# A change to a kernel

A Trainium2 kernel in raw Bass. Each change is traced through the code before it is run; then its result is given, and at the end why.

## The inputs

From the reference program:

~~~python
D_MODEL = 1024
BATCH = 1
SEQ = 128
DEPTH = 1
DEC_BATCH = 1
DEC_SEQ = 512
PAST_LEN = 128
GRID_W = 64
HEAD_DIM = 64
N_HEADS = D_MODEL // 128
N_KV_HEADS = N_HEADS // 4
KV_GROUP = N_HEADS // N_KV_HEADS
ATTN_CH = N_HEADS * HEAD_DIM
KV_CH = N_KV_HEADS * HEAD_DIM
CONV_CH = D_MODEL // 2
CONV_WIDTH = 31
POOL_WINDOWS = (2, 4, 8, 16)
POOL_GROUPS = 4
POOL_CH = D_MODEL // 2
POOL_GROUP_CH = POOL_CH // POOL_GROUPS
FOURIER_HEADS = 4
FOURIER_CH = D_MODEL // 2
FOURIER_HEAD_CH = FOURIER_CH // FOURIER_HEADS
MIX_WIDTH = ATTN_CH + CONV_CH + POOL_CH + FOURIER_CH
IN_COLS = ATTN_CH + 2 * KV_CH + 2 * CONV_CH + POOL_CH + FOURIER_CH
N_EXPERT_GROUPS = 4
EXPERTS_PER_GROUP = 4
N_EXPERTS = N_EXPERT_GROUPS * EXPERTS_PER_GROUP
TOP_K_IN_GROUP = 2
EXPERT_FF = D_MODEL // 4
ROPE_THETA = 10000.0
ROPE_PAIRS_PER_AXIS = HEAD_DIM // 4
Q_BLOCK = 128
EPS = 1e-6
N_MOD = 6
kernel_name = 'hybrid_flow_prefix_trunk_step'
~~~

The reference program's inputs, by name, type and shape:

~~~text
x_prompt: float32 [1, 128, 1024]
x_sample: float32 [1, 512, 1024]
cache_k: float32 [1, 1, 128, 2, 64]
cache_v: float32 [1, 1, 128, 2, 64]
c: float32 [1, 1024]
c_ctx: float32 [1024]
w_ada: float32 [1, 1024, 6144]
b_ada: float32 [1, 6144]
norm_mix: float32 [1, 1024]
norm_ffn: float32 [1, 1024]
w_in: float32 [1, 1024, 2816]
w_out: float32 [1, 2048, 1024]
q_norm: float32 [1, 64]
k_norm: float32 [1, 64]
conv_w: float32 [1, 31, 512]
conv_b: float32 [1, 512]
conv_ln_g: float32 [1, 512]
conv_ln_b: float32 [1, 512]
pool_w: float32 [1, 4, 128, 128]
pool_scale: float32 [1, 512]
router_group_w: float32 [1, 1024, 4]
router_group_b: float32 [1, 4]
router_expert_w: float32 [1, 1024, 16]
router_expert_b: float32 [1, 16]
moe_w_gate: float32 [1, 16, 1024, 256]
moe_w_up: float32 [1, 16, 1024, 256]
moe_w_down: float32 [1, 16, 256, 1024]
final_norm: float32 [1024]
~~~

## The kernel

This version passes the check below. Parts that the changes do not touch are left out, as marked.

~~~python
from contextlib import ExitStack
import numpy as np
import concourse.bass as bass
from concourse import mybir
P = 128
D = 1024
KB = D // P
N_LAT, N_CTX = 512, 128
TOK = N_LAT + N_CTX
TT = TOK // P
LT = N_LAT // P
HEADS, KV, HD = 8, 2, 64
GRP = HEADS // KV
QKV = (HEADS + 2 * KV) * HD
TAPS = 31
HALF = TAPS // 2
CU = HALF + N_LAT + HALF + N_CTX + HALF
CY = N_LAT + HALF + N_CTX
# ... lines 19 to 22 left out
CHUNK = 2048
NRAW = 4
# ... lines 25 to 29 left out
N_WIN = len(W_IN)
# ... lines 31 to 34 left out
C_ID, C_DCH, C_DPR, C_EDGE, N_CST = 0, 128, 384, 640, 768
R_U, R_TID, R_TRASH, R_E, R_IOTA, R_SUM, N_RT = 0, 128, 133, 136, 152, 168, 188
N_OV = 10
NTILE = NE + N_OV
Q1 = NE // 2
SETS = 3
def build(nc, x_prompt, x_sample, cache_k, cache_v, c, c_ctx, w_ada, b_ada, norm_mix, norm_ffn, w_in, w_out,
# ... lines 42 to 47 left out
    MUL, ADD, SUB = ALU.mult, ALU.add, ALU.subtract
    STREAM = [("ada", n) for n in range(6)] + [("w_in", 0), ("ada", 6), ("ada", 7), ("w_in", 1)]
# ... lines 50 to 54 left out
    WO_SLOT = [raw_of % NRAW for raw_of in (STREAM.index(("w_in", N_WIN - 2)), STREAM.index(("dft", 0)), STREAM.index(("dft", 1)), STREAM.index(("w_in", N_WIN - 1)))]
    ATT_SLOT = WO_SLOT[3]
    RAW = 16512
    HL = RAW + 32768
    XT = HL + 32768
    R1 = XT + 20480
    R2 = R1 + 40960
    L = R2 + 40960
    SM = L + 40960
    place = [SM]
    def at(name, shape, off, dt=f32):
        return nc.alloc_sbuf_tensor_at(name, [P] + shape, dt, offset=off)
# ... lines 67 to 74 left out
    raw = [at(f"raw{s}", [CHUNK], RAW + 8192 * s) for s in range(NRAW)]
    w_hi = [at(f"w_hi{s}", [CHUNK], HL + 16384 * s, f32r) for s in range(2)]
    w_lo = [at(f"w_lo{s}", [CHUNK], HL + 16384 * s + 8192, f32r) for s in range(2)]
    x = at("x", [TT, D], XT)
    hT = at("hT", [KB, 2, TOK], R1, f32r)
    xs = at("xs", [TT, D], L)
    xn = at("xn", [KB, TOK], R2)
    hf = [at(f"hf{s}", [TOK], R2 + 26912 + 2560 * s) for s in range(2)]
    a1q = at("a1q", [512], R2 + 32032)
    rows1 = at("rows1", [P], L + 35552)
    rows2 = at("rows2", [P], L + 36064)
    pool_u = at("pool_u", [4, PU], R2)
    pool_t = [at(f"pool_t{s}", [PU], R2 + 10624 + 2656 * s) for s in range(2)]
    cu = at("cu", [4, CU], R2 + 15936)
    cy = at("cy", [4, CY], R2 + 26912)
    gate_s = [at("gate_s0", [TOK], R2 + 37408), at("gate_s1", [TOK], L + 37888)]
    qkv = at("qkv", [TT, QKV], L)
    fu = at("fu", [TT, 512], L + 15360)
    qk_gain = at("qk_gain", [10 * HD], L + 25600)
    rope = at("rope", [LT, 2, HD // 2], L + 28160)
    qsq = [at(f"qsq{t}", [10 * HD], L + 15360 + 2560 * t if t < 4 else L + 29184) for t in range(TT)]
    cst = at("cst", [N_CST], L + 31744)
    pool_wt = at("pool_wt", [4, P], HL + 12288)
    fpq = at("fpq", [4, 2, TOK], R1)
    arow = at("arow", [2, 512], RAW + 8192 * ATT_SLOT)
    brow = at("brow", [2, 512], RAW + 8192 * ATT_SLOT + 4096)
    frow = at("frow", [512], RAW + 8192 * WO_SLOT[0])
    zc = [at(f"zc{b}", [TOK], L + 2560 * b) for b in range(4)]
# ... lines 103 to 108 stand in the diff
    kB = at("kB", [KV, 6 * P], HL + 18432, f32r)
    ks = [at(f"ks{s}", [2, KV, 2, HD], HL + 24576 + 2048 * s, f32r) for s in range(2)]
    ck, cv = at("ck", [KV * HD], HL + 31744), at("cv", [KV * HD], HL + 32256)
    v1 = at("v1", [6, KV, 3, HD], L + 15360)
    qs = [at(f"qs{s}", [LT, 2, HD], L + 24576 + 2048 * s, f32r) for s in range(3)]
    qc = at("qc", [HEADS, 2, HD], L + 30720, f32r)
    qT = [at(f"qT{s}", [N_LAT], o, f32r) for s, o in enumerate((L + 34816, L + 36864, L + 38912, RAW + 8192 * ATT_SLOT))]
    qT2 = [at(f"qT2{s}", [N_LAT], HL + 24576 + 2048 * s, f32r) for s in range(2)]
    pb = [at(f"pb{s}", [N_LAT], o) for s, o in enumerate([HL + 12288 + 2048 * n for n in range(3)] + [RAW + 8192 * ATT_SLOT + 2048 * n for n in (1, 2, 3)])]
    cx, dn = at("cx", [N_LAT], HL + 28672), at("dn", [N_LAT], HL + 30720)
    g2t = at("g2t", [2, D], L)
    fint = at("fint", [D], L + 8192)
    gain2t = at("gain2t", [2, D], L + 12288)
    sh2t = at("sh2t", [2, D], L + 20480)
    g1t = at("g1t", [2, D], L + 28672)
    wr = at("wr", [KB, 20], L + 36864)
    rt = at("rt", [N_RT], L + 37504)
    rbias = at("rbias", [20], L + 38272)
    wrc, shp = at("wrc", [KB, 2, 32], L + 38368), at("shp", [2, KB, 20], L + 4096)
    lgT = at("lgT", [TOK], L + 5376)
    h2k = [at(f"h2k{t}", [D], o) for t, o in enumerate((RAW + 8192, HL + 16384, HL + 20480, HL + 24576, HL + 28672))]
    x2T = at("x2T", [KB, TOK], RAW + 12288)
    sq_out = [at(f"sq_out{s}", [512], L + 2048 * s) for s in range(2)]
    rp = [R2 + 32768]
    def rsmall(name, shape, dt=f32):
        n = 4
        for s in shape:
            n *= s
        t = at(name, shape, rp[0], dt)
        rp[0] += n + (-n) % 32
        assert rp[0] <= R2 + 40960
# ... lines 140 to 154 left out
    M_SLOT = [R1 + 8192 * n for n in range(5)] + [R2 + 8192 * n for n in range(4)]
# ... lines 156 to 172 left out
    yo = [at(f"yo{s}", [D], R2 + 4096 * s) for s in range(2)]
    ysq = [at(f"ysq{s}", [D], R2 + 8192 + 4096 * s) for s in range(2)]
    ident, ones = small("ident", [P]), small("ones", [P])
    vec, tapw = small("vec", [N_ROWS]), small("tapw", [TAPS * 4])
# ... lines 177 to 188 left out
    def pair(n, w=TOK):
        return PS[:, 1024 * n:1024 * n + w]
# ... lines 191 to 202 left out
    dve_chain, pool_chain = sems("dve_chain pool_chain")
# ... lines 204 to 207 left out
    hi_made, lo_made, win_used, cleared, unit_ps, unit_out, glu_made, conv_made = sems(
        "hi_made lo_made win_used cleared unit_ps unit_out glu_made conv_made")
    qk_sq, qk_var, qk_rsraw, qk_made, pooled_made, arow_step, rows_sent = sems(
        "qk_sq qk_var qk_rsraw qk_made pooled_made arow_step rows_sent")
    sums_ps, mean_read, csq_made, fpq_ps, fpq_made, lnv_made, ln_raw, ln_app, silu_z, cmix_hi, cmix_lo = sems(
        "sums_ps mean_read csq_made fpq_ps fpq_made lnv_made ln_raw ln_app silu_z cmix_hi cmix_lo")
# ... lines 214 to 217 left out
    rd_made, cn_made, am_hi, am_lo = sems("rd_made cn_made am_hi am_lo")
    wo_hi, wo_lo, wo_used, mo_ps, x2_made = sems(
        "wo_hi wo_lo wo_used mo_ps x2_made")
    h2_made, x2T_ps, x2T_made, lg_ps, wrc_step = sems("h2_made x2T_ps x2T_made lg_ps wrc_step")
    gsub_made, gexp_made, A_made, rank_ps, slots_made, hot_made, idx_ps, idx_made, np_made, iota_in = sems(
        "gsub_made gexp_made A_made rank_ps slots_made hot_made idx_ps idx_made np_made iota_in")
    m_in = [sem(f"m_in{n}") for n in range(3 * SETS)]
    hid_made = [sem(f"hid_made{s}") for s in range(SETS)]
    xg_in = [sem(f"xg_in{q}") for q in range(2)]
    y_sent = [sem(f"y_sent{q}") for q in range(2)]
    g_hi, u_hi, gu_split, dh_made, dl_made, xt_ps, xt_hi, xt_lo, gu_ps, sg_made, ht_ps, ht_hi, ht_lo, dn_ps, ys_made, idxc_made = sems(
        "g_hi u_hi gu_split dh_made dl_made xt_ps xt_hi xt_lo gu_ps sg_made ht_ps ht_hi ht_lo dn_ps ys_made idxc_made")
    ya_in = [sem(f"ya_in{t}") for t in range(TT)]
    ya_scaled, y_made, x3_made, yo_made = sems("ya_scaled y_made x3_made yo_made")
    wa = w_ada[0].rearrange("(k p) n -> p k n", p=P)
    wi = w_in[0].rearrange("(k p) n -> p k n", p=P)
    wo = w_out[0].rearrange("(k p) n -> p k n", p=P)
    w_g = moe_w_gate[0].rearrange("e (p k) n -> p e k n", p=P)
    w_u = moe_w_up[0].rearrange("e (p k) n -> p e k n", p=P)
    w_d = moe_w_down[0].rearrange("e (f p) n -> p e f n", p=P)
    y_slots = y_rows.rearrange("(p s) n -> p s n", s=NTILE)
    vector_rows = ((ROW_C, c.rearrange("a (r p) -> (a r) p", p=P)),
                   (ROW_C + 8, c_ctx.rearrange("(r p) -> r p", p=P)),
                   (ROW_NMIX, norm_mix.rearrange("a (r p) -> (a r) p", p=P)),
                   (ROW_NFFN, norm_ffn.rearrange("a (r p) -> (a r) p", p=P)),
                   (ROW_FIN, final_norm.rearrange("(r p) -> r p", p=P)),
                   (ROW_BADA, b_ada.rearrange("a (r p) -> (a r) p", p=P)),
                   (ROW_CB, conv_b.rearrange("a (r p) -> (a r) p", p=P)),
                   (ROW_LG, conv_ln_g.rearrange("a (r p) -> (a r) p", p=P)),
# ... lines 247 to 253 stand in the diff
    def wo_count(i):
        s = WO_SLOT[i % NRAW]
        return s, 16 * (len(range(s, len(STREAM), NRAW)) + i // NRAW + 1)
    def wait_raw(eng, what, i):
        s, v = raw_count(STREAM.index((what, i))) if what != "w_out" else wo_count(i)
        eng.wait_ge(raw_in[s], v)
        return raw[s]
    UNITS_OF = [0 if k0 + nk < KB else 2 if what in WIDE else TT for k0, nk, _, _, what, _ in W_IN]
    FIRST_UNIT = [sum(UNITS_OF[:j]) for j in range(N_WIN)]
    N_UNITS = sum(UNITS_OF)
    UNIT_BANK = [0, 2, 4, 0] + [2, 3, 4, 5, 0] + [1, 2, 3, 4, 5] + [0, 2, 4, 0, 2, 4, 0, 2] + [4, 5, 0, 1, 2]
    UNIT_BANKS = [{b, b + 1} if n < 4 or 14 <= n < 22 else {b} for n, b in enumerate(UNIT_BANK)]
    UNIT_WAIT = [max([v + 1 for v in range(u) if UNIT_BANKS[u] & UNIT_BANKS[v]], default=0) for u in range(N_UNITS)]
    def unit_of(what, blk):
        j = [n for n in range(N_WIN) if W_IN[n][4] == what and UNITS_OF[n] and blk - W_IN[n][5] in range(UNITS_OF[n])][0]
        return FIRST_UNIT[j] + blk - W_IN[j][5]
    def wait_lo(eng, j):
        eng.wait_ge(lo_made, j + 1)
    def mixrow(k):
        return mix1[:, k] if k < 4 else mix2[:, k] if k < 8 else mix2[:, k - 8] if k < 12 else mix1[:, k - 8]
    def raw_set(i):
        return i % SETS if isinstance(i, int) else NE % SETS
    def hi_set(i):
        return i % 2 if isinstance(i, int) else 0
    def xt_set(i):
        return i % 2 if isinstance(i, int) else 0
    def set_count(i):
# ... lines 281 to 302 left out
    def _(sp):
        def chunk(n, src, k):
            s = n % NRAW
            sp.dma_start(raw[s][:, :].rearrange("p (k n) -> p k n", k=k), src).then_inc(raw_in[s], 16)
# ... lines 307 to 316 left out
        def w_out_chunk(i):
            n, cc, s = i // 4, WO_PART[i % 4], WO_SLOT[i % 4]
            if i >= NRAW:
                sp.wait_ge(wo_lo, i - NRAW + 1)
            sp.dma_start(raw[s][:, :].rearrange("p (k n) -> p k n", k=4), wo[:, 4 * cc:4 * cc + 4, n * 512:(n + 1) * 512]).then_inc(raw_in[s], 16)
        for row, src in vector_rows[0:6]:
            sp.dma_start(rows1[row:row + src.shape[0], :], src).then_inc(rows_in, 16)
# ... lines 324 to 361 left out
        row = mod_rows.rearrange("c (v n) -> c v n", v=4)
        for cnd in range(2):
            sp.dma_start(g1t[:, cnd, :], row[cnd, 0].partition_broadcast(P)).then_inc(g1_in, 16)
# ... lines 365 to 367 left out
        for cnd in range(2):
            sp.dma_start(sh2t[:, cnd, :], row[cnd, 1].partition_broadcast(P)).then_inc(tiles_in, 16)
            sp.dma_start(gain2t[:, cnd, :], row[cnd, 2].partition_broadcast(P)).then_inc(tiles_in, 16)
# ... lines 371 to 387 left out
        for cnd in range(2):
            sp.dma_start(g2t[:, cnd, :], row[cnd, 3].partition_broadcast(P)).then_inc(g1_in, 16)
# ... lines 390 to 417 left out
    def _(pe):
# ... lines 419 to 422 left out
        pe.transpose(bank(5, 128, 128 + 4 * TAPS), rows2[0:4 * TAPS, :], idc[0:4 * TAPS, 0:4 * TAPS]).then_inc(rowsT, 1)
        def transposes():
            for k in range(KB):
# ... lines 426 to 429 left out
                for t in range(TT):
                    tr = pe.transpose(pair(k % 3)[:, t * P:(t + 1) * P], xs[:, t, k * P:(k + 1) * P], idc)
                tr.then_inc(xT_ps, 1)
        def ada_chunk(n):
# ... lines 434 to 438 left out
            for j in range(4):
                mm = pe.matmul(bank(7 if n // KB == 1 else 6)[32 * j:32 * j + 2, :], condT[:, k, :], w[:, 512 * j:512 * (j + 1)], start=(k == 0), stop=(k == KB - 1))
            mm.then_inc(ada_used, 1)
# ... lines 442 to 456 left out
        for j, (k0, nk, _, cols, what, _) in enumerate(W_IN):
            wait_lo(pe, j)
            hi = w_hi[j % 2][:, :].rearrange("p (k n) -> p k n", k=nk)
            lo = w_lo[j % 2][:, :].rearrange("p (k n) -> p k n", k=nk)
            ends = k0 + nk == KB
            for v in range(2 if what in WIDE else TT):
                u = FIRST_UNIT[j] + v
                if UNIT_WAIT[u] and k0 == 0:
                    pe.wait_ge(unit_out, UNIT_WAIT[u])
                for k in range(nk):
                    first, last = k0 + k == 0, k0 + k == KB - 1
                    if u == 0:
                        pe.wait_ge(hlo_made, k + 1)
                    if what in WIDE:
                        out = halves(UNIT_BANK[u] // 2)
                        wh, wl = hi[:, k, v * P:(v + 1) * P], lo[:, k, v * P:(v + 1) * P]
                        for c in range(2):
                            tok = slice(c * TOK // 2, (c + 1) * TOK // 2)
                            pe.matmul(out[:, c], wh, hT[:, k, 0, tok], start=first, stop=False)
                            pe.matmul(out[:, c], wh, hT[:, k, 1, tok], start=False, stop=False)
                        for c in range(2):
                            tok = slice(c * TOK // 2, (c + 1) * TOK // 2)
                            mm = pe.matmul(out[:, c], wl, hT[:, k, 0, tok], start=False, stop=last)
                    else:
                        tok = slice(v * P, (v + 1) * P)
                        out = bank(UNIT_BANK[u], 0, cols)
                        mm = split_mm(out, hT[:, k0 + k, 0, tok], hT[:, k0 + k, 1, tok], hi[:, k, :], lo[:, k, :], first, last)
                if ends:
                    mm.then_inc(unit_ps, 1)
            if not ends:
                mm.then_inc(win_used, 1)
# ... lines 488 to 497 stand in the diff
        def keys_T(kt):
            if kt == 0:
                pe.wait_ge(arow_step, 3)
            pe.wait_ge(klo_made, kt + 1)
            if kt >= 2:
                pe.wait_ge(kT_made, kt - 1)
            for n in range(4):
                hl, j = n // 2, n % 2
                tr = pe.transpose(bank(6 + kt % 2, n * P, (n + 1) * P), ks[kt % 2][:, hl, j, :, :].rearrange("p a d -> p (a d)").bitcast(f32), ident[:, :])
            tr.then_inc(kT_ps, 1)
        for n in range(8):
            h, part = n // 2, n % 2
            if n >= 3:
                pe.wait_ge(fpq_made, n - 2)
            out = pair((1 + n) % 3)
            for t in range(LT):
                half = raw[raw_count(STREAM.index(("dft", t // 2)))[0]][:, t % 2 * 1024 + part * 512:t % 2 * 1024 + (part + 1) * 512]
                pe.matmul(out[:, 0:N_LAT], fu[:, t, h * P:(h + 1) * P], half, start=(t == 0), stop=(t == LT - 1))
            pe.matmul(out[:, N_LAT:TOK], fu[:, LT, h * P:(h + 1) * P], cst[:, C_DPR + part * P:C_DPR + (part + 1) * P],
                      start=True, stop=True).then_inc(fpq_ps, 1)
            if n == 0:
                pe.wait_ge(arow_step, 1)
                for g in range(2):
                    for b in range(4):
                        tr = pe.transpose(bank(6 + g, b * P, (b + 1) * P), arow[:, g, b * P:(b + 1) * P], ident[:, :])
                tr.then_inc(arow_step, 1)
            if n >= 2:
                keys_T(n - 2)
        for h in range(4):
# ... lines 527 to 529 left out
            out = pair(h % 3)
            for a, b in ((0, N_LAT), (N_LAT, TOK)):
                pe.matmul(out[:, a:b], cst[:, C_DCH:C_DCH + P], fpq[:, h, 0, a:b], start=True, stop=False)
                mm = pe.matmul(out[:, a:b], cst[:, C_DCH + P:C_DCH + 2 * P], fpq[:, h, 1, a:b], start=False, stop=True)
            mm.then_inc(fm_ps, 1)
        pe.wait_ge(poolw_in, 16)
        pe.wait_ge(pooled_made, 1)
        for g in range(4):
# ... lines 538 to 541 left out
            out = pair(PM_PAIR[g])
# ... lines 543 to 553 left out
        def scores(u, t):
# ... lines 555 to 558 left out
            if u < HEADS:
# ... lines 560 to 563 left out
                mm = pe.matmul(bank(n % 2), q, kH[:, g, 0:512], start=True, stop=True)
            else:
                g = u - HEADS
                for j in range(GRP):
                    mm = pe.matmul(bank(n % 2, j * P, (j + 1) * P), qT[u % 4][:, j * P:(j + 1) * P], kH[:, g, 640:768], start=True, stop=True)
            mm.then_inc(s_ps, 1)
# ... lines 570 to 578 left out
        def values(u, kt):
# ... lines 580 to 584 left out
            if u < HEADS:
                o = u % 2
                mm = pe.matmul(out, v1[:, kt, u // GRP, o:o + 2, :].rearrange("p a d -> p (a d)"), pb[n % 6][:, :], start=(kt == 0), stop=(kt == 4))
            else:
                for o in range(2):
                    half = slice(o * 256, (o + 1) * 256)
                    mm = pe.matmul(out[:, half], v1[:, 5, u - HEADS, o:o + 2, :].rearrange("p a d -> p (a d)"), pb[n % 6][:, half], start=True, stop=True)
            mm.then_inc(pv_step, 1)
        for u in range(3):
            to_rows("q", u)
        pe.wait_ge(pm_lo, 3)
        for u in range(2):
            for t in range(LT):
                scores(u, t)
        pe.wait_ge(v1_made, 6)
        pe.wait_ge(kB_set, 2)
        pe.wait_ge(pm_lo, 4)
        to_rows("m", 0)
        for u in range(UNITS):
            scores_T(u, 0)
            if u + 1 < UNITS:
                to_rows("m", u + 1)
            for kt in range(n_keys(u)):
                if u + 2 < UNITS and kt < (LT if u + 2 < HEADS else 1):
                    scores(u + 2, kt)
                if kt + 1 < n_keys(u):
                    scores_T(u, kt + 1)
                values(u, kt)
                if kt == 3 and u + 3 < UNITS:
# ... lines 614 to 621 stand in the diff
                pe.wait_ge(x2T_made, t - 1)
            out = pair((2, 3, 2, 3, 0)[t], D)
            for k in range(KB):
                tr = pe.transpose(out[:, k * P:(k + 1) * P], x[:, t, k * P:(k + 1) * P], ident[:, :])
            tr.then_inc(x2T_ps, 1)
        def logits(a, b):
            pe.wait_ge(x2T_made, b)
            for h in range(2):
                for j in range(4):
                    k = 4 * h + j
                    mm = pe.matmul(pair(1)[32 * j:32 * j + 32, a * P:b * P], wrc[:, k, a // LT, :], x2T[:, k, a * P:b * P], start=(h == 0), stop=(h == 1))
            mm.then_inc(lg_ps, 1)
        def logits_by_token(t):
            return pe.matmul(bank(4, 20 * t, 20 * t + 20), lgT[:, t * P:(t + 1) * P], rt[:, R_SUM:R_SUM + 20], start=True, stop=True)
# ... lines 636 to 643 stand in the diff
            hi = w_hi[i % 2][:, :].rearrange("p (k n) -> p k n", k=4)
            lo = w_lo[i % 2][:, :].rearrange("p (k n) -> p k n", k=4)
            for t in range(TT):
                if n and i % 4 == 0 and t >= 3:
                    pe.wait_ge(x2_made, t - 2)
                tok = slice(t * P, (t + 1) * P)
                for kk in range(4):
                    m = mixrow(4 * cc + kk)
                    mm = split_mm(bank((2 + 5 * n + t) % 8), m[:, 0, tok], m[:, 1, tok], hi[:, kk, :], lo[:, kk, :], i % 4 == 0 and kk == 0, i % 4 == 3 and kk == 3)
                if i % 4 == 3:
                    mm.then_inc(mo_ps, 1)
                if i == N_WO - 1 and t == 2:
                    rows_T(0)
                if i == N_WO - 1 and t == 3:
                    rows_T(1)
            if i % 4 < 3:
                mm.then_inc(wo_used, 1)
            if i == 5:
                pe.wait_ge(wrc_step, 1)
                pe.matmul(bank(5, 0, 40), ones[:, :], shs[:, :, :].rearrange("p c n -> p (c n)"), start=True, stop=True).then_inc(wrc_step, 1)
        for t in range(2, TT):
            rows_T(t)
        logits(0, LT)
        logits(LT, TT)
        pe.wait_ge(rt_in, 80)
        pe.wait_ge(x2T_made, TT + 1)
        for t in range(LT):
            logits_by_token(t)
# ... lines 672 to 676 left out
        pe.matmul(bank(1, 128, 128 + TT * NE), ones[:, :], used, start=True, stop=True).then_inc(rank_ps, 1)
        pe.wait_ge(hot_made, 1)
        for n in range(2 * TT):
            a, t = n // TT, n % TT
            mm = pe.matmul(bank(0, 0, NTILE + 2), lane_hot[:, a, t, :], tile_row[:, a, t, :], start=(n == 0), stop=(n == 2 * TT - 1))
        mm.then_inc(idx_ps, 1)
        def tokens(i, q, count):
# ... lines 684 to 686 left out
            out = pair(3 if isinstance(i, int) and i == 1 else 0, D)
            if isinstance(i, int) and i == 0:
                pe.wait_ge(idx_made, 1)
            rows = xg[q][:, :].rearrange("p (c k) -> p k c", k=KB)
            for k in range(KB):
                tr = pe.transpose(out[:, k * P:(k + 1) * P], rows[:, k], ident[:, :])
            tr.then_inc(xt_ps, 1)
        def gate_up(i):
# ... lines 695 to 698 left out
            for k in range(KB):
# ... lines 700 to 702 left out
                mm = pe.matmul(out, xt_l[q][:, k, :], gu_hi[q][:, k, :], start=False, stop=(k == KB - 1))
            mm.then_inc(gu_ps, 1)
# ... lines 705 to 711 left out
        def down(i):
# ... lines 713 to 717 left out
            for f in range(2):
                for n in range(2):
                    half = slice(n * 512, (n + 1) * 512)
                    mm = split_mm(bank(6 + n), ht_h[q][:, f, :], ht_l[q][:, f, :], d_hi[q][:, f, half], d_lo[s][:, f, half], f == 0, f == 1)
            mm.then_inc(dn_ps, 1)
# ... lines 723 to 742 left out
    def _(act):
        act.dma_start(cst[:, C_ID:C_ID + P], cst_d[:, C_ID:C_ID + P]).then_inc(cst_in, 16)
        for row, src in vector_rows[6:10]:
            act.dma_start(rows1[row:row + src.shape[0], :], src).then_inc(rows_in, 16)
        act.dma_start(rows2[0:4 * TAPS, :], conv_w[0].rearrange("w (r p) -> (w r) p", p=P)).then_inc(rows_in, 16)
# ... lines 748 to 759 left out
        def split_hi(j):
# ... lines 761 to 765 left out
            act.activation(w_hi[j % 2][:, :], wait_raw(act, "w_in", j)[:, :], ACT.Copy).then_inc(hi_made, 1)
# ... lines 767 to 779 left out
        for j, (k0, nk, col, cols, what, blk0) in enumerate(W_IN):
# ... lines 781 to 784 left out
            for v in range(UNITS_OF[j]):
# ... lines 786 to 788 left out
                blk = blk0 + v
                if what in ("u", "pool"):
                    dst, edge = (cu[:, blk, :], HALF) if what == "u" else (pool_u[:, blk, :], PPAD)
# ... lines 792 to 794 left out
                elif what == "gate":
                    if blk >= 2:
                        act.wait_ge(glu_made, blk - 1)
                    act.activation(gate_s[blk % 2][:, :].rearrange("p (h x) -> p h x", h=2), out, ACT.Sigmoid).then_inc(unit_out, 1)
# ... lines 799 to 817 left out
        for n in range(8):
            act.wait_ge(fpq_ps, n + 1)
            act.activation(fpq[:, n // 2, n % 2, :], pair((1 + n) % 3), ACT.Copy).then_inc(fpq_made, 1)
# ... lines 821 to 846 left out
        def take_out(u):
            act.wait_ge(pv_step, key_count(u, n_keys(u)))
            if u < HEADS:
                if u % 2 == 0 and u:
                    act.wait_ge(am_lo, u // 2)
# ... lines 852 to 854 left out
            else:
                act.wait_ge(am_lo, u - HEADS + 4)
                for o in range(2):
                    a, b, half = 64 * o, 64 * (1 - o), slice(256 * o, 256 * o + 256)
                    act.activation(cx[a:a + 64, 0:256], bank(6 + u % 2)[a:a + 64, half], ACT.Copy)
                    ins = act.activation(dn[a:a + 64, 0:256], bank(6 + u % 2)[b:b + 64, half], ACT.Copy)
                ins.then_inc(cx_made, 1)
# ... lines 862 to 868 left out
        for h in range(4):
            act.wait_ge(fm_ps, h + 1)
            act.activation(mix1[:, 4 + h, 0, :], pair(h % 3), ACT.Copy).then_inc(fm_hi, 1)
# ... lines 872 to 875 left out
        for g in range(4):
# ... lines 877 to 879 left out
            act.activation(mix2[:, g, 0, :], pair(PM_PAIR[g]), ACT.Copy, scale=vec[:, ROW_PS + g:ROW_PS + g + 1]).then_inc(pm_hi, 1)
        act.wait_ge(rows_sent, 64)
        for u in range(3):
            rows_out("q", u)
        rows_out("m", 0)
        for u in range(UNITS):
            probs(u, 0)
            if u + 3 < HEADS:
                queries_hi(u + 3)
            if u + 1 < UNITS:
                rows_out("m", u + 1)
            if n_keys(u) > 1:
                probs(u, 1)
            if u:
                take_out(u - 1)
            for kt in range(2, n_keys(u)):
                probs(u, kt)
            if u + 3 < UNITS:
                rows_out("q", u + 3)
            if u >= 2 and u % 2 == 0:
                attn_hi(u // 2 - 1)
            if u == HEADS + 1:
                attn_hi(4)
        def wo_split(i):
            wait_raw(act, "w_out", i)
            if i == 0:
                act.wait_ge(pv_step, key_count(UNITS, 0))
            if i >= 2:
                j = i - 2
                if j % 4 < 3:
                    act.wait_ge(wo_used, 3 * (j // 4) + j % 4 + 1)
# ... lines 911 to 918 stand in the diff
            act.wait_ge(mean_read, blk + 1)
            act.activation(csq[:, blk, :], cy[:, blk, :], ACT.Square).then_inc(csq_made, 1)
        wo_split(2)
        act.wait_ge(out_sent, 32)
        act.wait_ge(lnv_made, 1)
        act.activation(ln_r[:, :], ln_v[:, :], ACT.Ln).then_inc(ln_raw, 1)
        act.wait_ge(ln_raw, 1)
        act.activation(ln_r[:, :], ln_r[:, :], ACT.Exp, scale=-0.5).then_inc(ln_raw, 1)
        def silu(blk):
            act.wait_ge(ln_app, blk + 1)
            for a, b, o in ((0, N_LAT, 0), (N_LAT, TOK, HALF)):
                act.activation(zc[blk][:, a:b], cy[:, blk, a + o:b + o], ACT.Silu, bias=vec[:, ROW_LB + blk:ROW_LB + blk + 1],
                               scale=vec[:, ROW_LG + blk:ROW_LG + blk + 1]).then_inc(silu_z, 1)
        for blk in range(4):
            silu(blk)
        act.wait_ge(silu_z, 8)
        for blk in range(4):
            act.activation(mix2[:, 4 + blk, 0, :], zc[blk][:, :], ACT.Copy).then_inc(cmix_hi, 1)
        def square(n, t):
            act.wait_ge(x2_made, TT * n + t + 1)
            if n or t >= 2:
                act.wait_ge(sq_made, TT + TT * n + t - 1)
            act.activation(sq_out[(TT * n + t) % 2][:, :], x[:, t, n * 512:(n + 1) * 512], ACT.Square, accum_out=ss[:, TT * n + t:TT * n + t + 1]).then_inc(sq_made, 1)
        def root(a, b, count):
            act.wait_ge(var_made, count)
            act.activation(rs_x[:, a:b], var_x[:, a:b], ACT.Sqrt).then_inc(rs_raw, 1)
        def rows_out_T(t):
            act.wait_ge(x2T_ps, t + 1)
            act.activation(x2T[:, :, t * P:(t + 1) * P], pair((2, 3, 2, 3, 0)[t], D).rearrange("p (k n) -> p k n", k=KB), ACT.Copy).then_inc(x2T_made, 1)
        def logits_out(n, a, b):
            act.wait_ge(lg_ps, n)
            act.activation(lgT[:, a * P:b * P], pair(1)[:, a * P:b * P], ACT.Copy).then_inc(x2T_made, 1)
        for i in range(3, 6):
            wo_split(i)
        for t in range(TT):
            square(0, t)
        wo_split(6)
        wo_split(7)
# ... lines 957 to 989 left out
        def tokens_hi(i):
            act.wait_ge(xt_ps, i + 1)
            act.activation(xt_h[xt_set(i)][:, :, :].rearrange("p k n -> p (k n)"), pair(3 if isinstance(i, int) and i == 1 else 0, D), ACT.Copy).then_inc(xt_hi, 1)
# ... lines 993 to 998 left out
        def out_rows(i):
# ... lines 1000 to 1005 left out
            act.activation(ys[q][:, :], pair(3, D), ACT.Copy).then_inc(ys_made, 1)
# ... lines 1007 to 1050 left out
    def _(pool):
        def link(ins, n=[0]):
            ins.then_inc(pool_chain, 1)
            n[0] += 1
            pool.wait_ge(pool_chain, n[0])
        pool.memset(ones[:, :], 1.0).then_inc(ones_set, 1)
# ... lines 1057 to 1066 left out
        for g, w in enumerate(WINDOWS):
# ... lines 1068 to 1087 left out
            ins = pool.tensor_tensor(pool_u[:, g, mid], src[:, mid], pool_u[:, g, mid], SUB)
            if g < 3:
                link(ins)
        ins.then_inc(pooled_made, 1)
# ... lines 1092 to 1098 left out
        pool.wait_ge(am_lo, 6)
        for i in range(1, N_WO):
            pool.wait_ge(wo_hi, i + 1)
            if i == 1:
                pool.wait_ge(wo_lo, 1)
            pool.tensor_tensor(w_lo[i % 2][:, :], raw[WO_SLOT[i % 4]][:, :], w_hi[i % 2][:, :].bitcast(f32), SUB).then_inc(wo_lo, 1)
# ... lines 1105 to 1134 left out
    def _(dve):
        def link(ins, n=[0]):
            ins.then_inc(dve_chain, 1)
            n[0] += 1
            dve.wait_ge(dve_chain, n[0])
# ... lines 1140 to 1151 left out
        dve.tensor_copy(tapw[:, :], bank(5, 128, 128 + 4 * TAPS)).then_inc(vec_made, 1)
# ... lines 1153 to 1158 left out
        for k in range(KB):
            dve.wait_ge(xT_ps, k + 1)
            dve.tensor_copy(xn[:, k, :], pair(k % 3)).then_inc(xn_made, 1)
        def split_lo(j):
            dve.wait_ge(hi_made, j + 1)
            dve.tensor_tensor(w_lo[j % 2][:, :], raw[raw_count(STREAM.index(("w_in", j)))[0]][:, :], w_hi[j % 2][:, :].bitcast(f32), SUB).then_inc(lo_made, 1)
# ... lines 1165 to 1168 left out
                               vec[:, ROW_BADA:ROW_BADA + 16].rearrange("p (j b) -> p j b", j=4).unsqueeze(3).broadcast_to([P, 4, 4, 2]), ADD))
        dve.scalar_tensor_tensor(out=gain1[:, :, :], in0=mods[:, 8:16, :], scalar=1.0,
                                 in1=vec[:, ROW_NMIX:ROW_NMIX + 8].unsqueeze(2).broadcast_to([P, 8, 2]), op0=ADD, op1=MUL).then_inc(gain_made, 1)
        dve.wait_ge(gain_made, 1)
        def modulate(k):
            if k >= 2:
                dve.wait_ge(hlo_made, k - 1)
            for cnd, (a, b) in enumerate(((0, N_LAT), (N_LAT, TOK))):
                ins = dve.tensor_scalar(hf[k % 2][:, a:b], xn[:, k, a:b], gain1[:, k, cnd:cnd + 1], mods[:, k, cnd:cnd + 1], MUL, ADD)
            ins.then_inc(hf_made, 1)
        modulate(0)
        for k in range(KB):
            if k + 1 < KB:
                modulate(k + 1)
            dve.wait_ge(hhi_made, k + 1)
            dve.tensor_tensor(hT[:, k, 1, :], hf[k % 2][:, :], hT[:, k, 0, :].bitcast(f32), SUB).then_inc(hlo_made, 1)
        def glu(blk):
            dve.wait_ge(unit_out, unit_of("gate", blk) + 1)
            link(dve.tensor_tensor(cu[:, blk, HALF:HALF + N_LAT], cu[:, blk, HALF:HALF + N_LAT], gate_s[blk % 2][:, 0:N_LAT], MUL))
            dve.tensor_tensor(cu[:, blk, 2 * HALF + N_LAT:2 * HALF + TOK], cu[:, blk, 2 * HALF + N_LAT:2 * HALF + TOK],
                              gate_s[blk % 2][:, N_LAT:TOK], MUL).then_inc(glu_made, 1)
        taps = [(blk, i) for blk in range(4) for i in range(TAPS)]
        def conv(count):
            for _ in range(count):
                blk, i = taps.pop(0)
                w = tapw[:, 4 * i + blk:4 * i + blk + 1]
                if i == 0:
                    dve.wait_ge(glu_made, blk + 1)
# ... lines 1197 to 1206 stand in the diff
                link(dve.tensor_reduce(ss_qk[:, 10 * t:10 * t + 10], qsq[t][:, :].rearrange("p (h d) -> p h d", d=HD), AX.X, ADD))
            dve.tensor_scalar(ss_qk[:, :], ss_qk[:, :], 1.0 / HD, EPS, MUL, ADD).then_inc(qk_var, 1)
        def normal_qk(t):
            heads = qkv[:, t, 0:640].rearrange("p (h d) -> p h d", d=HD)
            link(dve.tensor_tensor(heads, heads, rs_qk[:, 10 * t:10 * t + 10].unsqueeze(2).broadcast_to([P, 10, HD]), MUL))
            ins = dve.tensor_tensor(qkv[:, t, 0:640], qkv[:, t, 0:640], qk_gain[:, :], MUL)
            if t == LT:
                ins.then_inc(qk_made, 1)
                return
            link(ins)
            two = qkv[:, t, 0:640].rearrange("p (h i a) -> p a h i", h=10, a=2)
            x0, x1 = two[:, 0], two[:, 1]
            cos = rope[:, t, 0:1, :].broadcast_to([P, 10, HD // 2])
            sin = rope[:, t, 1:2, :].broadcast_to([P, 10, HD // 2])
            tv = qsq[2 * (t % 2)][:, :].rearrange("p (a h i) -> p a h i", a=2, h=10)
            zv = qsq[2 * (t % 2) + 1][:, :].rearrange("p (a h i) -> p a h i", a=2, h=10)
            if t >= 2:
                dve.wait_ge(qk_made, t)
            dve.tensor_tensor(tv[:, 0], x0, cos, MUL)
            dve.tensor_tensor(tv[:, 1], x1, sin, MUL)
            dve.tensor_tensor(zv[:, 0], x0, sin, MUL)
            link(dve.tensor_tensor(zv[:, 1], x1, cos, MUL))
            link(dve.tensor_tensor(x0, tv[:, 0], tv[:, 1], SUB))
            dve.tensor_tensor(x1, zv[:, 0], zv[:, 1], ADD).then_inc(qk_made, 1)
        split_lo(1)
        split_lo(2)
        glu(0)
# ... lines 1234 to 1268 left out
        for j in range(2):
            ins = dve.scalar_tensor_tensor(out=arow[32 * j:32 * j + 2, 1, :], in0=arow[32 * j:32 * j + 2, 1, :], scalar=1.0, in1=frow[32 * j:32 * j + 2, :], op0=ADD, op1=MUL)
            if j == 0:
                link(ins)
        ins.then_inc(arow_step, 1)
        conv(6)
        dve.wait_ge(arow_step, 2)
        for g in range(2):
            quads = bank(6 + g).rearrange("p (b j y) -> p j b y", b=4, j=4)[:, 2 - 2 * g:4 - 2 * g, :, 0:2]
            ins = dve.tensor_copy(mods[:, 8 * g:8 * g + 8, :].rearrange("p (j b) c -> p j b c", j=2), quads)
        ins.then_inc(arow_step, 1)
        for kt in range(6):
# ... lines 1281 to 1284 left out
            for j in range(KV):
                ins = dve.tensor_tensor(ks[kt % 2][:, 1, j, :, :], k2[:, j:j + 1, :].broadcast_to([P, 2, HD]),
                                        ks[kt % 2][:, 0, j, :, :].bitcast(f32), SUB)
            ins.then_inc(klo_made, 1)
            conv(3)
        conv(8)
        def queries_lo(u):
            dve.wait_ge(qs_hi, u + 1 if u < 3 else u + 2)
            dve.tensor_tensor(qs[u % 3][:, :, 1, :], qkv[:, 0:LT, u * HD:(u + 1) * HD], qs[u % 3][:, :, 0, :].bitcast(f32), SUB).then_inc(qs_lo, 1)
# ... lines 1294 to 1308 left out
        def negated(u):
# ... lines 1310 to 1312 left out
            else:
                m = m.rearrange("p (o b) -> p o b", o=2).unsqueeze(3)
                rows = qc[:, GRP * (u - HEADS):GRP * (u - HEADS) + GRP, 1, 0:2].rearrange("p (b o) x -> p o b x", o=2)
                hi, lo = rows[:, :, :, 0:1], rows[:, :, :, 1:2]
            link(dve.tensor_scalar(hi, m, -1.0, None, MUL))
            dve.scalar_tensor_tensor(out=lo, in0=m, scalar=-1.0, in1=hi.bitcast(f32), op0=MUL, op1=SUB).then_inc(m_made, 1)
# ... lines 1319 to 1327 left out
        def attn_lo(e):
# ... lines 1329 to 1335 left out
            dve.tensor_tensor(lo, src, hi.bitcast(f32), SUB).then_inc(am_lo, 1)
        for h in range(4):
            dve.wait_ge(fm_hi, h + 1)
            dve.tensor_tensor(mix1[:, 4 + h, 1, :], pair(h % 3), mix1[:, 4 + h, 0, :].bitcast(f32), SUB).then_inc(fm_lo, 1)
# ... lines 1340 to 1342 left out
        dve.tensor_tensor(qc[:, :, 1, :], qkv[:, LT, 0:512].rearrange("p (h d) -> p h d", h=HEADS), qc[:, :, 0, :].bitcast(f32), SUB).then_inc(qs_lo, 1)
        conv(2)
        for g in range(4):
            dve.wait_ge(pm_hi, g + 1)
            dve.scalar_tensor_tensor(out=mix2[:, g, 1, :], in0=pair(PM_PAIR[g]), scalar=vec[:, ROW_PS + g:ROW_PS + g + 1],
                                     in1=mix2[:, g, 0, :].bitcast(f32), op0=MUL, op1=SUB).then_inc(pm_lo, 1)
        conv(4)
        for u in range(2):
            for t in range(LT):
                row_max(u, t)
        for u in range(UNITS):
            e = u // 2 - 1 if u % 2 == 0 else 4 if u == UNITS - 1 else -1
            turns = 0 if u + 2 >= UNITS else LT if u + 2 < HEADS else 1
            if u + 3 < HEADS:
                queries_lo(u + 3)
            if turns:
                row_max(u + 2, 0)
            if e >= 0:
                inverse(e, 0)
            if turns > 1:
                row_max(u + 2, 1)
            if e >= 0:
                inverse(e, 1)
            if turns > 1:
                row_max(u + 2, 2)
            if e >= 0:
                normal(e)
            if turns > 1:
                row_max(u + 2, 3)
# ... lines 1372 to 1381 stand in the diff
        dve.wait_ge(out_sent, 32)
# ... lines 1383 to 1388 stand in the diff
        dve.wait_ge(lnv_made, 1)
        dve.wait_ge(ln_raw, 2)
        newton(ln_r[:, :], ln_v[:, :], csq[:, 0, :])
        for blk in range(4):
            dve.tensor_tensor(cy[:, blk, :], cy[:, blk, :], ln_r[:, :], MUL).then_inc(ln_app, 1)
        for blk in range(4):
            dve.wait_ge(cmix_hi, blk + 1)
            dve.tensor_tensor(mix2[:, 4 + blk, 1, :], zc[blk][:, :], mix2[:, 4 + blk, 0, :].bitcast(f32), SUB).then_inc(cmix_lo, 1)
        def mixed(n, t):
            dve.wait_ge(mo_ps, TT * n + t + 1)
            half = slice(n * 512, (n + 1) * 512)
            b = bank((2 + 5 * n + t) % 8)
            link(dve.tensor_tensor(b, b, g1t[:, 0 if t < LT else 1, half], MUL))
            dve.tensor_tensor(x[:, t, half], x[:, t, half], b, ADD).then_inc(x2_made, 1)
        def variance(a, b):
            dve.wait_ge(sq_made, 2 * TT + b)
            link(dve.tensor_tensor(ss[:, a:b], ss[:, a:b], ss[:, TT + a:TT + b], ADD))
            dve.tensor_scalar(var_x[:, a:b], ss[:, a:b], 1.0 / D, EPS, MUL, ADD).then_inc(var_made, 1)
        def modulated(t):
            cnd = 0 if t < LT else 1
            link(dve.scalar_tensor_tensor(out=h2k[t][:, :], in0=x[:, t, :], scalar=rs_x[:, t:t + 1], in1=gain2t[:, cnd, :], op0=MUL, op1=MUL))
            dve.tensor_tensor(h2k[t][:, :], h2k[t][:, :], sh2t[:, cnd, :], ADD).then_inc(h2_made, 1)
        dve.wait_ge(g1_in, 32)
        for t in range(TT):
            mixed(0, t)
        dve.wait_ge(rt_in, 80)
        link(dve.memset(wrc[:, :, :, :], 0.0))
        for cnd in range(2):
# ... lines 1417 to 1447 left out
        dve.tensor_tensor(ge4[:, :, :], gl, wide(gm), SUB).then_inc(gsub_made, 1)
# ... lines 1449 to 1455 left out
        link(dve.scalar_tensor_tensor(out=e2[:, :, :], in0=oh1[:, :, :], scalar=-3e38, in1=e_in[:, :, :], op0=MUL, op1=ADD))
        link(dve.tensor_reduce(m2[:, :], e2[:, :, :], AX.X, ALU.max))
        dve.tensor_tensor(pe2[:, :], m2[:, :], m1[:, :], SUB).then_inc(gsub_made, 1)
# ... lines 1459 to 1482 left out
        link(dve.scalar_tensor_tensor(out=lane[:, :, :], in0=fl[:, :, :], scalar=float(-P), in1=at_rank[:, :, :], op0=MUL, op1=ADD))
# ... lines 1484 to 1494 left out
        link(dve.tensor_tensor(c1[:, :], ov_incl, n_ov[:, :], SUB))
        link(dve.scalar_tensor_tensor(out=c1[:, :], in0=c1[:, :], scalar=float(NE - 1), in1=rt[:, R_E:R_E + NE], op0=ADD, op1=SUB))
# ... lines 1497 to 1499 left out
        link(dve.scalar_tensor_tensor(out=tile[:, :, :], in0=fl[:, :, :], scalar=0.5, in1=at_ov[:, :, :], op0=ALU.is_ge, op1=MUL))
        link(dve.tensor_tensor(tile[:, :, :], tile[:, :, :], at_e[:, :, :], ADD))
        flat_of = lambda v: v[:, :, :].rearrange("p a t -> p (a t)")
        link(dve.tensor_tensor(row_no[:, :, :], rt[:, R_TID:R_TID + TT].unsqueeze(1).broadcast_to([P, 2, TT]), lane[:, :, :], SUB))
# ... lines 1504 to 1529 left out
        link(dve.scalar_tensor_tensor(out=posf[:, :, :], in0=lane[:, :, :], scalar=float(NTILE), in1=tile[:, :, :], op0=MUL, op1=ADD))
        dve.tensor_copy(slots[:, :, :], posf[:, :, :]).then_inc(slots_made, 1)
        def gate_up_lo(i, u):
            q, s = hi_set(i), raw_set(i)
            dve.wait_ge((g_hi, u_hi)[u], i + 1)
            dve.tensor_tensor(gu_lo[s][u][:, :, :], m_raw[3 * s + u][:, :].rearrange("p (k n) -> p k n", k=KB),
                              gu_hi[q][:, :, u * FF:(u + 1) * FF].bitcast(f32), SUB).then_inc(gu_split, 1)
        def tokens_lo(i):
            q = xt_set(i)
            dve.wait_ge(xt_hi, i + 1)
            dve.tensor_tensor(xt_l[q][:, :, :].rearrange("p k n -> p (k n)"), pair(3 if isinstance(i, int) and i == 1 else 0, D),
                              xt_h[q][:, :, :].rearrange("p k n -> p (k n)").bitcast(f32), SUB).then_inc(xt_lo, 1)
# ... lines 1542 to 1544 left out
        def hidden_lo(i):
            q = hi_set(i)
            dve.wait_ge(ht_hi, i + 1)
            dve.tensor_tensor(ht_l[q][:, :, :].rearrange("p f n -> p (f n)"), bank(4, 0, FF),
                              ht_h[q][:, :, :].rearrange("p f n -> p (f n)").bitcast(f32), SUB).then_inc(ht_lo, 1)
        def down_lo(i):
            q, s = hi_set(i), raw_set(i)
            dve.wait_ge(dh_made, i + 1)
            dve.tensor_tensor(d_lo[s][:, :, :].rearrange("p f n -> p (f n)"), m_raw[3 * s + 2][:, :],
                              d_hi[q][:, :, :].rearrange("p f n -> p (f n)").bitcast(f32), SUB).then_inc(dl_made, 1)
# ... lines 1555 to 1657 left out
~~~

## The check

Each version is built for the chip and then run in the instruction-level simulator with its race detector on. The run must end, and the outputs must be finite and agree with the reference within bounds. A version can fail by a data race, a semaphore race, a deadlock, NaN or inf, wrong values, a read of memory that it has not written, or a refusal by the build. The simulator fills memory that was never written with NaN and refuses most reads of bytes that still belong to an earlier tile. The race detector takes semaphore waits and drains, with what follows from them, as order. Queue order serves between TensorE's matmuls and transposes, except in the row-tile case below; on another engine it does not order a compute instruction's write after an earlier compute instruction's read, whatever the distance. It also counts as data races, when nothing orders them, two engines on one PSUM bank and 32-partition quadrant, reads included; two matmuls from different row tiles of one tiling mode into one bank and quadrant; and two Pool instructions in which different Q7 cores both read or both write the same 16 partitions, the cores being counted from each operand's start partition. A wait on an engine's compute instruction covers its earlier compute instructions. Most reads of SBUF or PSUM bytes last written under another tensor's name are refused, padding included.

## Change 1, to the kernel above

~~~diff
--- before.py
+++ after.py
@@ -103,6 +103,7 @@
     ln_v = at("ln_v", [CY], L + 10240)
     ln_r = at("ln_r", [CY], L + 12864)
     csq = at("csq", [4, CY], L + 15488)
+    csum = at("csum", [CY], R2 + 37408)
     mix1 = at("mix1", [KB, 2, TOK], R1, f32r)
     mix2 = at("mix2", [KB, 2, TOK], R2, f32r)
     kH = at("kH", [KV, 6 * P], HL, f32r)
@@ -247,7 +248,7 @@
                    (ROW_LB, conv_ln_b.rearrange("a (r p) -> (a r) p", p=P)),
                    (ROW_PS, pool_scale.rearrange("a (r p) -> (a r) p", p=P)))
     N_WO = 8
-    WO_PART = (0, 2, 3, 1)
+    WO_PART = (2, 3, 0, 1)
     PM_PAIR = (2, 0, 1, 3)
     def raw_count(n):
         return n % NRAW, 16 * (n // NRAW + 1)
@@ -488,10 +489,9 @@
             for n in range(KB + 2 * j, min(KB + 2 * j + 2, N_ADA)):
                 ada_chunk(n)
         pe.wait_ge(unit_out, N_UNITS)
-        def over_channels(out, rows):
-            for blk in range(4):
-                for a, b in ((0, 512), (512, CY)):
-                    mm = pe.matmul(out[:, a:b], ones[:, :], rows[:, blk, a:b], start=(blk == 0), stop=(blk == 3))
+        def over_channels(out, row):
+            for a, b in ((0, 512), (512, CY)):
+                mm = pe.matmul(out[:, a:b], ones[:, :], row[:, a:b], start=True, stop=True)
             return mm
         for n in range(N_DFT):
             wait_raw(pe, "dft", n)
@@ -614,8 +614,7 @@
                     to_rows("q", u + 3)
         pe.wait_ge(ones_set, 1)
         pe.wait_ge(conv_made, 4)
-        over_channels(pair(0, CY), cy).then_inc(sums_ps, 1)
-        pe.wait_ge(am_lo, 6)
+        over_channels(pair(0, CY), csum).then_inc(sums_ps, 1)
         def rows_T(t):
             pe.wait_ge(x2_made, TT + t + 1)
             if t == 2 or t == 3:
@@ -636,8 +635,10 @@
         for i in range(N_WO):
             n, cc = i // 4, WO_PART[i % 4]
             if i == 1:
-                pe.wait_ge(csq_made, 4)
-                over_channels(pair(0, CY), csq).then_inc(sums_ps, 1)
+                pe.wait_ge(csq_made, 5)
+                over_channels(pair(0, CY), csq[:, 0, :]).then_inc(sums_ps, 1)
+            if i == 2:
+                pe.wait_ge(am_lo, 6)
             if i == 3:
                 pe.wait_ge(cmix_lo, 4)
             pe.wait_ge(wo_lo, i + 1)
@@ -911,8 +912,8 @@
                 else:
                     act.wait_ge(mo_ps, TT * (j // 4 + 1))
             act.activation(w_hi[i % 2][:, :], raw[WO_SLOT[i % 4]][:, :], ACT.Copy).then_inc(wo_hi, 1)
+        wo_split(0)
         take_out(UNITS - 1)
-        wo_split(0)
         attn_hi(5)
         wo_split(1)
         for blk in range(4):
@@ -1197,10 +1198,15 @@
                     ins = dve.tensor_scalar(cy[:, blk, :], cu[:, blk, 0:CY], w, vec[:, ROW_CB + blk:ROW_CB + blk + 1], MUL, ADD)
                 else:
                     ins = dve.scalar_tensor_tensor(out=cy[:, blk, :], in0=cu[:, blk, i:i + CY], scalar=w, in1=cy[:, blk, :], op0=MUL, op1=ADD)
-                if i < TAPS - 1:
+                if i < TAPS - 1 or blk >= 2:
                     link(ins)
-                else:
+                if i == TAPS - 1 and blk == 2:
+                    link(dve.tensor_tensor(csum[:, :], cy[:, 0, :], cy[:, 1, :], ADD))
+                if i == TAPS - 1 and blk >= 2:
+                    ins = dve.tensor_tensor(csum[:, :], csum[:, :], cy[:, blk, :], ADD)
+                if i == TAPS - 1:
                     ins.then_inc(conv_made, 1)
+                    dve.wait_ge(conv_made, blk + 1)
         def squares_sum():
             for t in range(TT):
                 dve.wait_ge(qk_sq, t + 1)
@@ -1372,10 +1378,10 @@
             if e >= 0:
                 attn_lo(e)
             conv(min(len(taps), 3))
+        dve.wait_ge(wo_hi, 1)
+        dve.tensor_tensor(w_lo[0][:, :], raw[WO_SLOT[0]][:, :], w_hi[0][:, :].bitcast(f32), SUB).then_inc(wo_lo, 1)
         inverse(5, 0)
         inverse(5, 1)
-        dve.wait_ge(wo_hi, 1)
-        dve.tensor_tensor(w_lo[0][:, :], raw[WO_SLOT[0]][:, :], w_hi[0][:, :].bitcast(f32), SUB).then_inc(wo_lo, 1)
         normal(5)
         attn_lo(5)
         dve.wait_ge(sums_ps, 1)
@@ -1383,6 +1389,12 @@
         link(dve.tensor_scalar(ln_v[:, :], pair(0, CY), -1.0 / 512, None, MUL))
         for blk in range(4):
             dve.tensor_tensor(cy[:, blk, :], cy[:, blk, :], ln_v[:, :], ADD).then_inc(mean_read, 1)
+        for blk in range(1, 4):
+            dve.wait_ge(csq_made, blk + 1)
+            ins = dve.tensor_tensor(csq[:, 0, :], csq[:, 0, :], csq[:, blk, :], ADD)
+            if blk < 3:
+                link(ins)
+        ins.then_inc(csq_made, 1)
         dve.wait_ge(sums_ps, 2)
         dve.wait_ge(mean_read, 4)
         dve.tensor_scalar(ln_v[:, :], pair(0, CY), 1.0 / 512, EPS, MUL, ADD).then_inc(lnv_made, 1)
~~~

### Trace

**Step 1. The hunks in order.**
- A new SBUF tensor `csum`, `[CY]` f32, at R2 + 37408.
- `WO_PART` becomes (2, 3, 0, 1): the row quarter of `w_out` for each chunk.
- `over_channels` takes one row and issues two matmuls, each `start=True, stop=True`.
- PE: the first sum reads `csum`; `pe.wait_ge(am_lo, 6)` leaves that place.
- PE: at i == 1 it waits `csq_made` 5 and sums `csq[:, 0, :]`; at i == 2 it waits `am_lo` 6.
- ACT: `wo_split(0)` goes ahead of `take_out(UNITS - 1)`.
- DVE `conv`: links and `csum` additions, plus a wait on `conv_made`.
- DVE: the first `w_lo[0]` subtraction goes ahead of `inverse(5, ...)`.
- DVE: `csq[:, 0]` gathers rows 1..3, then raises `csq_made`.

**Step 2. Space of `csum`.** CY = 512 + 15 + 128 = 655, so 2620 bytes: R2 + 37408..40028. `cy` ends at 26912 + 10480 = 37392. `gate_s0` covers 37408..39968, and `mix2[7]` covers 35840..40960. Could a late gate read collide? `csum` is first written at the end of blk 2. That block's tap 0 waits `glu_made` 3, which completes glu(2), the last user of `gate_s[0]`; glu itself waited for ACT's write. Could `mix2[7]` be written before PE reads `csum`? ACT writes it after `silu_z` 8, which follows `ln_app`, `lnv_made` and `sums_ps` 1. The `rsmall` tensors also lie here, but they share these bytes with `mix2[7]`, whose readers come later still. Left-out allocations cannot be checked.

**Step 3. `conv` by hand.** In blk 0, taps 0..29 link; tap 30 raises `conv_made` to 1 and DVE waits 1. Blk 1 likewise reaches 2. In blk 2, tap 30 links, then csum = cy0 + cy1 links, then csum += cy2 raises 3, waited. In blk 3, tap 30 links, then csum += cy3 raises 4, waited. Each read of `cy` and `csum` has a completion wait before it. No instruction gets both increments, since `ins` is rebound after the link. The gap columns of `cy` are computed over the whole CY, as the conv call spans 0:CY. PE's `conv_made` 4 therefore covers the finished `csum`.

**Step 4. First sum.** The matmuls write columns 0..511 of bank 0 and 512..654 of bank 1, each as its own group. The operands `ones` and `csum` are both f32 in SBUF. The partition sum of cy0+..+cy3 equals the earlier accumulated sum, so the factor -1/512 still fits.

**Step 5. What did the removed `am_lo` 6 protect at i = 0?** Chunk 0 now has cc = 2: mixrow 8..11 = `mix2[:, 0..3]`, the pool rows. PE had waited `pm_lo` 4 before `to_rows("m", 0)`. Chunk 1 has cc = 3: mixrow 12..15 = `mix1[:, 4..7]`. Their `fm_lo` instructions precede `pm_lo` on DVE, so the same wait covers them. Chunk 2 has cc = 0, `mix1[:, 0..3]`, after the `am_lo` 6 wait at i == 2. Chunk 3 has cc = 1, `mix2[:, 4..7]`, after `cmix_lo` 4. For i = 4..7 everything is complete. SP and PE both index `WO_PART[i % 4]`, so weights and rows match.

**Step 6. PSUM at i = 0.** For n = 0, bank (2 + t) % 8 gives 2..6. Bank 6 last held unit 8's output. ACT reads it in `take_out(8)` inside the loop at u = 9, before `wo_split(0)`. PE waits `wo_lo` 1, DVE's instruction waited `wo_hi` 1, and a wait covers earlier ACT work. Bank 7 holds unit 9 and is read by `take_out(9)`, now after `wo_hi` 1. Its first new writer is i = 4, t = 0, since (2 + 5) % 8 = 7; `am_lo` 6 at i == 2 came first, and attention lo 5 depends on that take-out. DVE reading `pair(0)` uses banks 0 and 1, apart from 2..6. Does `inverse` or `normal` read PSUM? Their bodies are left out; the printed `take_out` puts the output and denominators in SBUF `cx` and `dn`.

**Step 7. SBUF under ACT's move.** `w_hi[0]` is HL..HL + 8192, over `kH`. Its `wait_ge(pv_step, key_count(UNITS, 0))` stays inside `wo_split(0)`, so all value products, and the scores they need, are done. `take_out(9)` writes `cx` at HL + 28672 and `dn` at HL + 30720, disjoint from it. Those bytes lie in `w_lo[1]`, which Pool writes only after `am_lo` 6.

**Step 8. SBUF under DVE's move.** `w_lo[0]` is HL + 8192..16384, over `pb[0]` and `pb[1]`, read by PE before the pv count. Could `inverse(5, ...)` need something there? Its results had to outlive this same write, which sat between inverse and normal. Only private scratch of the unprinted body would be exposed.

**Step 9. Cycles.** ACT: `wo_split(0)` needs the chunk and pv. `take_out(9)` needs `am_lo` 5, raised by DVE at u = 9 before it waits `wo_hi` 1. DVE then makes `wo_lo` 1, waits for take_out(9) and attn_hi(5), and reaches `sums_ps` 1, which PE raised before its i loop. ACT's squares follow `mean_read`. DVE raises `csq_made` 5, PE sums, and DVE proceeds. `wo_split(2)` needs `wo_used` 1, given by i = 0 before PE's `csq_made` wait. PE at i == 2 needs `am_lo` 6, already reached. Chunk 0's SP wait is left out; since its split formerly preceded `attn_hi(5)`, it cannot hang on `am_lo` 6.

**Step 10. `csq_made` has two incrementers.** Can a wait be met by the wrong one? ACT raises it four times in order. DVE waits 2, 3, 4 and adds its one afterward; waits 2..4 can be met only by ACT, and wait 5 needs all. PE is the only one printed that waits 5. Not a semaphore race.

**Step 11. `csq` data.** The blk 1 and blk 2 additions link; the blk 3 addition carries the increment PE waits for. `newton` takes `csq[:, 0, :]` as scratch after `sums_ps` 2, so PE has read it. DVE's later rewrite of `cy` follows `csq_made` 4, so ACT's squares have read it. PE's second write of `pair(0)` follows DVE's linked read of the first sum, ordered through `csq_made` 5.

**Step 12. Buffer turnover.** `w_out_chunk(4)` waits `wo_lo` 1, after both readers of `raw[WO_SLOT[0]]`. Pool's i = 2 write of `w_lo[0]` waits `wo_hi` 3, which waited `wo_used` 1. SP's left-out waits for `g1t` are unseen; the printed readers of `qs`, `qc` and `qT` end before `wo_hi` 1.

**Step 13. Weighing.** No fault follows from the printed lines. The riskiest new access is PE's i = 0 write of bank 6 without `am_lo` 6; `pe.wait_ge(wo_lo, i + 1)` closes it through `wo_hi` 1 after `take_out(8)`. The remaining doubt is the unprinted body of `inverse` and SP's waits. The forecast is a pass.

Verdict before the run: it passes the check (chance of passing: 88 in 100).

### Result

The version passed the check. It also gave the right result on a Trainium2 chip.

## Why change 1 passed

A near version failed with a data race:

~~~text
RaceCondition: Single-core race (core 0)
WRITE(csum_95) without proper synchronization with prior op WRITE(gate_s0_71) which is Activation instruction #74, but this WRITE is only synchronized with Activation instructions through #72.
Prior Instruction I-4159 : ACT Activation wait:S[glu_made]>=1 out=[dt.float32@gate_s0_71_set:[[640, 128], [1, 640]]] in=[dt.float32@ps_set+2048:[[4096, 128], [512, 2], [1, 320]], 0, 1, 0] func=ActivationFunctionType.Sigmoid  update:S[unit_out]++1
[cut]
~~~

From that version to this one:

~~~diff
--- before.py
+++ after.py
@@ -249,5 +249,5 @@
                    (ROW_PS, pool_scale.rearrange("a (r p) -> (a r) p", p=P)))
     N_WO = 8
-    WO_PART = (0, 2, 3, 1)
+    WO_PART = (2, 3, 0, 1)
     PM_PAIR = (2, 0, 1, 3)
     def raw_count(n):
@@ -616,5 +616,4 @@
         pe.wait_ge(conv_made, 4)
         over_channels(pair(0, CY), csum).then_inc(sums_ps, 1)
-        pe.wait_ge(am_lo, 6)
         def rows_T(t):
             pe.wait_ge(x2_made, TT + t + 1)
@@ -639,4 +638,6 @@
                 pe.wait_ge(csq_made, 5)
                 over_channels(pair(0, CY), csq[:, 0, :]).then_inc(sums_ps, 1)
+            if i == 2:
+                pe.wait_ge(am_lo, 6)
             if i == 3:
                 pe.wait_ge(cmix_lo, 4)
@@ -912,6 +913,6 @@
                     act.wait_ge(mo_ps, TT * (j // 4 + 1))
             act.activation(w_hi[i % 2][:, :], raw[WO_SLOT[i % 4]][:, :], ACT.Copy).then_inc(wo_hi, 1)
+        wo_split(0)
         take_out(UNITS - 1)
-        wo_split(0)
         attn_hi(5)
         wo_split(1)
@@ -1198,8 +1199,10 @@
                 else:
                     ins = dve.scalar_tensor_tensor(out=cy[:, blk, :], in0=cu[:, blk, i:i + CY], scalar=w, in1=cy[:, blk, :], op0=MUL, op1=ADD)
-                if i < TAPS - 1 or blk:
+                if i < TAPS - 1 or blk >= 2:
                     link(ins)
-                if i == TAPS - 1 and blk:
-                    ins = dve.tensor_tensor(csum[:, :], cy[:, 0, :] if blk == 1 else csum[:, :], cy[:, blk, :], ADD)
+                if i == TAPS - 1 and blk == 2:
+                    link(dve.tensor_tensor(csum[:, :], cy[:, 0, :], cy[:, 1, :], ADD))
+                if i == TAPS - 1 and blk >= 2:
+                    ins = dve.tensor_tensor(csum[:, :], csum[:, :], cy[:, blk, :], ADD)
                 if i == TAPS - 1:
                     ins.then_inc(conv_made, 1)
@@ -1376,8 +1379,8 @@
                 attn_lo(e)
             conv(min(len(taps), 3))
+        dve.wait_ge(wo_hi, 1)
+        dve.tensor_tensor(w_lo[0][:, :], raw[WO_SLOT[0]][:, :], w_hi[0][:, :].bitcast(f32), SUB).then_inc(wo_lo, 1)
         inverse(5, 0)
         inverse(5, 1)
-        dve.wait_ge(wo_hi, 1)
-        dve.tensor_tensor(w_lo[0][:, :], raw[WO_SLOT[0]][:, :], w_hi[0][:, :].bitcast(f32), SUB).then_inc(wo_lo, 1)
         normal(5)
         attn_lo(5)
~~~

`csum` at R2 + 37408..40028 lies over `gate_s0` at R2 + 37408..39968. ACT writes `gate_s0` for gate blocks 0 and 2. The near version first wrote `csum` at the end of conv block 1, from `cy[:, 0, :] if blk == 1`. By then DVE had waited only `glu_made` 2. That covers gate block 1, not ACT's Sigmoid for block 2. The message shows this pair: a WRITE of `csum_95` against the prior WRITE of `gate_s0_71` by I-4159, which waits `glu_made` >= 1, as `act.wait_ge(glu_made, blk - 1)` gives for blk 2. DVE was synchronized only through Activation #72, and the write is #74.

Here the first `csum` write stands under `if i == TAPS - 1 and blk == 2`. Tap 0 of that block has run `dve.wait_ge(glu_made, blk + 1)`, which is 3. The increment to 3 comes from `glu(2)`, which waited `unit_out` for gate block 2 and then read `gate_s[0]`. So both ACT's write and DVE's last read are complete. Block 3 uses `gate_s[1]`, at L + 37888.

The rule is the checker's, from its description and the message: the overwrite needs a wait chain that covers the earlier write. The pass and the chip result agree with that chain.

The trace in hindsight. The forecast was right. Step 2 decided it: it placed `csum` over `gate_s0` and closed the overlap with `glu_made` 3, the very difference from the near version. Step 13 ranked bank 6 as riskiest, but the near run raised the `gate_s0` overlap. Step 8 on the scratch of `inverse`, step 9 on SP's wait for chunk 0, and step 12 on SP's waits for `g1t` rested on left-out lines. The pass shows that the checker found no fault in those places.

To carry over. When a new buffer reuses the bytes of a two-slot rotating buffer, find the last block that uses that slot and check that the first write to the new buffer follows a wait covering that block's writer and reader, not merely an earlier block's.
